# NSA compression MLP: first layer computed with blocks as the stationary operand, then GELU and a PE transpose back to hidden-major layout

A Trainium2 kernel in raw Bass, reviewed for correctness before it was run.

## The reference

~~~python
import math
import jax, jax.numpy as jnp
from jax import lax
import numpy as np
D_MODEL = 1024
BATCH = 1
SEQ = 256
DEPTH = 2
N_A_LAYERS = DEPTH // 2
N_B_LAYERS = DEPTH - N_A_LAYERS
N_DENSE = (DEPTH + 1) // 2
N_MOE = DEPTH // 2
HGRN_HEADS = 8
HGRN_HEAD_DIM = D_MODEL // HGRN_HEADS
HGRN_CHUNK = 64
NSA_HEADS = 16
NSA_KV_HEADS = 4
NSA_HPG = NSA_HEADS // NSA_KV_HEADS
NSA_HEAD_DIM = D_MODEL // NSA_HEADS
N_BRANCH = 3
CMP_BLOCK = 32
CMP_STRIDE = 16
CMP_HIDDEN = 256
SLC_BLOCK = 64
SLC_TOP = 16
WINDOW = 512
Q_BLOCK = 128
REL_BUCKETS = 32
REL_MAX_DIST = 2048
FFN_DIM = 2816
N_EXPERTS = 8
TOP_K = 2
EXPERT_DIM = 3584
NORM_EPS = 1e-6
NEG_INF = -1e30
FORCE_BONUS = 1e4
kernel_name = "hybrid_hgrn2_nsa_yoco_moe"
def rmsnorm(x, g):
    xf = x.astype(jnp.float32)
    y = xf * lax.rsqrt(jnp.mean(xf * xf, axis=-1, keepdims=True) + NORM_EPS)
    return (y * g.astype(jnp.float32)).astype(x.dtype)
def rel_bucket(dist):
    max_exact = REL_BUCKETS // 2
    d = jnp.maximum(dist, 0)
    large = max_exact + (jnp.log(jnp.maximum(d, 1).astype(jnp.float32) / max_exact)
                         / math.log(REL_MAX_DIST / max_exact) * (REL_BUCKETS - max_exact)).astype(jnp.int32)
    large = jnp.minimum(large, REL_BUCKETS - 1)
    return jnp.where(d < max_exact, d, large)
def masked_softmax(logits, mask):
    p = jax.nn.softmax(jnp.where(mask, logits, NEG_INF), axis=-1)
    return p * mask
def swiglu(x, w_gu, w_down):
    gate, up = jnp.split(x @ w_gu, 2, axis=-1)
    return (jax.nn.silu(gate) * up) @ w_down
def moe_swiglu(xn, w_router, w_gu, w_down):
    logits = (xn @ w_router).astype(jnp.float32)
    top_v, top_i = lax.top_k(logits, TOP_K)
    top_w = jax.nn.softmax(top_v, axis=-1)
    gates = jnp.sum(jax.nn.one_hot(top_i, N_EXPERTS, dtype=jnp.float32) * top_w[..., None], axis=-2)
    out = jnp.zeros(xn.shape, jnp.float32)
    for e in range(N_EXPERTS):
        out = out + gates[..., e:e + 1] * swiglu(xn, w_gu[e], w_down[e]).astype(jnp.float32)
    return out.astype(xn.dtype)
def hgrn2_mixer(xn, w_in, w_out, o_norm_g, lb):
    B, T, D = xn.shape
    H, dh, C = HGRN_HEADS, HGRN_HEAD_DIM, HGRN_CHUNK
    nC = T // C
    q, f, i, g = jnp.split(xn @ w_in, 4, axis=-1)
    fgate = lb + (1.0 - lb) * jax.nn.sigmoid(f.astype(jnp.float32))
    k = 1.0 - fgate
    def chunks(t):
        return t.astype(jnp.float32).reshape(B, nC, C, H, dh).transpose(1, 0, 3, 2, 4)
    qc, kc, vc = chunks(q), chunks(k), chunks(i)
    bc = jnp.cumsum(chunks(jnp.log(fgate)), axis=3)
    tril = jnp.tril(jnp.ones((C, C), bool))
    def step(S, inp):
        qj, kj, vj, bj = inp
        rel = bj[:, :, :, None, :] - bj[:, :, None, :, :]
        dec = jnp.where(tril[:, :, None], jnp.exp(jnp.minimum(rel, 0.0)), 0.0)
        attn = jnp.einsum('bhsud,bhud->bhsu', qj[:, :, :, None, :] * dec, kj)
        o = (jnp.einsum('bhsu,bhue->bhse', attn, vj)
             + jnp.einsum('bhsd,bhde->bhse', qj * jnp.exp(bj), S))
        b_last = bj[:, :, -1, :]
        S = (jnp.exp(b_last)[..., None] * S
             + jnp.einsum('bhud,bhue->bhde', kj * jnp.exp(b_last[:, :, None, :] - bj), vj))
        return S, o
    S0 = jnp.zeros((B, H, dh, dh), jnp.float32)
    _, o = lax.scan(step, S0, (qc, kc, vc, bc))
    o = o.transpose(1, 0, 3, 2, 4).reshape(B, T, H, dh)
    o = rmsnorm(o, o_norm_g).reshape(B, T, D) * jax.nn.silu(g.astype(jnp.float32))
    return o.astype(xn.dtype) @ w_out
def compress_blocks(t, pos, w1, w2):
    B, T, Hk, dh = t.shape
    ch = t.reshape(B, T // CMP_STRIDE, CMP_STRIDE, Hk, dh)
    blocks = jnp.concatenate([ch[:, :-1], ch[:, 1:]], axis=2) + pos[None, None, :, None, :]
    flat = blocks.transpose(0, 1, 3, 2, 4).reshape(B, -1, Hk, CMP_BLOCK * dh)
    return jax.nn.gelu(flat @ w1) @ w2
def nsa_shared_kv(h, kv_norm_g, w_kv, k_norm_g, cmp_pos_k, cmp_w1_k, cmp_w2_k,
                  cmp_pos_v, cmp_w1_v, cmp_w2_v):
    B, T, _ = h.shape
    G, dh = NSA_KV_HEADS, NSA_HEAD_DIM
    kv = (rmsnorm(h, kv_norm_g) @ w_kv).reshape(B, T, N_BRANCH, 2, G, dh)
    k, v = kv[:, :, :, 0], kv[:, :, :, 1]
    k_cmp = rmsnorm(compress_blocks(k[:, :, 0], cmp_pos_k, cmp_w1_k, cmp_w2_k), k_norm_g[0])
    v_cmp = compress_blocks(v[:, :, 0], cmp_pos_v, cmp_w1_v, cmp_w2_v)
    k_slc = rmsnorm(k[:, :, 1], k_norm_g[1])
    k_win = rmsnorm(k[:, :, 2], k_norm_g[2])
    n_sel = T // SLC_BLOCK
    def heads(t):
        return t.transpose(0, 2, 1, 3)
    def blocked(t):
        return heads(t).reshape(B, G, n_sel, SLC_BLOCK, dh)
    def padded(t):
        return jnp.pad(heads(t), ((0, 0), (0, 0), (WINDOW, 0), (0, 0)))
    return (heads(k_cmp), heads(v_cmp), blocked(k_slc), blocked(v[:, :, 1]),
            padded(k_win), padded(v[:, :, 2]))
def nsa_mixer(xn, w_in, w_out, q_norm_g, rel_bias, k_cmp, v_cmp, k_slc, v_slc, k_win, v_win):
    B, T, _ = xn.shape
    G, HP, dh = NSA_KV_HEADS, NSA_HPG, NSA_HEAD_DIM
    n_cmp = k_cmp.shape[2]
    n_sel = T // SLC_BLOCK
    n_top = min(SLC_TOP, n_sel)
    n_qb = T // Q_BLOCK
    f32 = jnp.float32
    proj = xn @ w_in
    q = rmsnorm(proj[..., :NSA_HEADS * dh].reshape(B, T, G, HP, dh), q_norm_g) * (dh ** -0.5)
    q = q.transpose(0, 2, 3, 1, 4)
    gates = jax.nn.sigmoid(proj[..., NSA_HEADS * dh:].astype(f32)).reshape(
        B, T, G, HP, N_BRANCH).transpose(0, 2, 3, 1, 4)
    tb = rel_bias.T.reshape(G, HP, REL_BUCKETS)
    cs = np.arange(n_cmp)[:, None] * CMP_STRIDE
    ss = np.arange(n_sel)[None, :] * SLC_BLOCK
    ov = np.clip(np.minimum(cs + CMP_BLOCK, ss + SLC_BLOCK) - np.maximum(cs, ss), 0, None)
    overlap = jnp.asarray(ov / CMP_BLOCK, dtype=f32)
    cmp_end = jnp.arange(n_cmp, dtype=jnp.int32) * CMP_STRIDE + (CMP_BLOCK - 1)
    blk = jnp.arange(n_sel, dtype=jnp.int32)
    dist_w_np = np.arange(Q_BLOCK)[:, None] + WINDOW - np.arange(Q_BLOCK + WINDOW)[None, :]
    win_mask = jnp.asarray((dist_w_np >= 0) & (dist_w_np < WINDOW))
    bias_w = tb[:, :, rel_bucket(jnp.asarray(dist_w_np, jnp.int32))]
    bi = jnp.arange(B)[:, None, None, None]
    gi = jnp.arange(G)[None, :, None, None]
    gi6 = jnp.arange(G)[None, :, None, None, None, None]
    hi6 = jnp.arange(HP)[None, None, :, None, None, None]
    def block(i):
        s0 = i * Q_BLOCK
        t = s0 + jnp.arange(Q_BLOCK, dtype=jnp.int32)
        qi = lax.dynamic_slice_in_dim(q, s0, Q_BLOCK, axis=3)
        gq = lax.dynamic_slice_in_dim(gates, s0, Q_BLOCK, axis=3)
        dist_c = t[:, None] - cmp_end[None, :]
        lc = jnp.einsum('bghqd,bgnd->bghqn', qi, k_cmp).astype(f32) + tb[:, :, rel_bucket(dist_c)]
        pc = masked_softmax(lc, dist_c >= 0)
        o_cmp = jnp.einsum('bghqn,bgnd->bghqd', pc, v_cmp.astype(f32))
        imp = jnp.einsum('bghqn,ns->bgqs', pc, overlap)
        cur = (t // SLC_BLOCK)[:, None]
        forced = (blk[None, :] == 0) | (blk[None, :] == cur) | (blk[None, :] == cur - 1)
        causal = blk[None, :] * SLC_BLOCK <= t[:, None]
        score = jnp.where(causal, imp + jnp.where(forced, FORCE_BONUS, 0.0), NEG_INF)
        _, top_i = lax.top_k(score, n_top)
        ks = k_slc[bi, gi, top_i]
        vs = v_slc[bi, gi, top_i]
        pos = top_i[..., None] * SLC_BLOCK + jnp.arange(SLC_BLOCK, dtype=jnp.int32)
        dist_s = t[None, None, :, None, None] - pos
        ls = (jnp.einsum('bghqd,bgqnsd->bghqns', qi, ks).astype(f32)
              + tb[gi6, hi6, rel_bucket(dist_s)[:, :, None]])
        ps = masked_softmax(ls.reshape(B, G, HP, Q_BLOCK, n_top * SLC_BLOCK),
                            (dist_s >= 0).reshape(B, G, 1, Q_BLOCK, n_top * SLC_BLOCK))
        o_slc = jnp.einsum('bghqm,bgqmd->bghqd', ps,
                           vs.reshape(B, G, Q_BLOCK, n_top * SLC_BLOCK, dh).astype(f32))
        kw = lax.dynamic_slice_in_dim(k_win, s0, Q_BLOCK + WINDOW, axis=2)
        vw = lax.dynamic_slice_in_dim(v_win, s0, Q_BLOCK + WINDOW, axis=2)
        kpos = s0 - WINDOW + jnp.arange(Q_BLOCK + WINDOW, dtype=jnp.int32)
        lw = jnp.einsum('bghqd,bgkd->bghqk', qi, kw).astype(f32) + bias_w
        pw = masked_softmax(lw, win_mask & (kpos >= 0)[None, :])
        o_win = jnp.einsum('bghqk,bgkd->bghqd', pw, vw.astype(f32))
        return gq[..., 0:1] * o_cmp + gq[..., 1:2] * o_slc + gq[..., 2:3] * o_win
    outs = lax.map(block, jnp.arange(n_qb, dtype=jnp.int32))
    o = outs.transpose(1, 0, 4, 2, 3, 5).reshape(B, T, NSA_HEADS * dh)
    return o.astype(xn.dtype) @ w_out
def setup_inputs(seed: int = 0) -> dict:
    key = jax.random.key(seed)
    ks = jax.random.split(key, 32)
    f32 = jnp.float32
    H, dh, G = NSA_HEADS, NSA_HEAD_DIM, NSA_KV_HEADS
    def nrm(k, shape, fan_in):
        return jax.random.normal(k, shape, f32) * fan_in ** -0.5
    def gain(k, shape):
        return 1.0 + 0.02 * jax.random.normal(k, shape, f32)
    return {
        'x': jax.random.normal(ks[0], (BATCH, SEQ, D_MODEL), f32),
        'norm_mix_g': gain(ks[1], (DEPTH, D_MODEL)),
        'norm_ffn_g': gain(ks[2], (DEPTH, D_MODEL)),
        'a_w_in': nrm(ks[3], (N_A_LAYERS, D_MODEL, 4 * D_MODEL), D_MODEL),
        'a_w_out': nrm(ks[4], (N_A_LAYERS, D_MODEL, D_MODEL), D_MODEL),
        'a_onorm_g': gain(ks[5], (N_A_LAYERS, HGRN_HEAD_DIM)),
        'lb_param': 0.1 * jax.random.normal(ks[6], (DEPTH, D_MODEL), f32),
        'kv_norm_g': gain(ks[7], (D_MODEL,)),
        'w_kv': nrm(ks[8], (D_MODEL, N_BRANCH * 2 * G * dh), D_MODEL),
        'k_norm_g': gain(ks[9], (N_BRANCH, dh)),
        'cmp_pos_k': 0.02 * jax.random.normal(ks[10], (CMP_BLOCK, dh), f32),
        'cmp_w1_k': nrm(ks[11], (CMP_BLOCK * dh, CMP_HIDDEN), CMP_BLOCK * dh),
        'cmp_w2_k': nrm(ks[12], (CMP_HIDDEN, dh), CMP_HIDDEN),
        'cmp_pos_v': 0.02 * jax.random.normal(ks[13], (CMP_BLOCK, dh), f32),
        'cmp_w1_v': nrm(ks[14], (CMP_BLOCK * dh, CMP_HIDDEN), CMP_BLOCK * dh),
        'cmp_w2_v': nrm(ks[15], (CMP_HIDDEN, dh), CMP_HIDDEN),
        'b_w_in': nrm(ks[16], (N_B_LAYERS, D_MODEL, H * dh + N_BRANCH * H), D_MODEL),
        'b_w_out': nrm(ks[17], (N_B_LAYERS, H * dh, D_MODEL), H * dh),
        'b_qnorm_g': gain(ks[18], (N_B_LAYERS, dh)),
        'rel_bias': 0.2 * jax.random.normal(ks[19], (REL_BUCKETS, H), f32),
        'ffn_w_gu': nrm(ks[20], (N_DENSE, D_MODEL, 2 * FFN_DIM), D_MODEL),
        'ffn_w_down': nrm(ks[21], (N_DENSE, FFN_DIM, D_MODEL), FFN_DIM),
        'moe_router': nrm(ks[22], (N_MOE, D_MODEL, N_EXPERTS), D_MODEL),
        'moe_w_gu': nrm(ks[23], (N_MOE, N_EXPERTS, D_MODEL, 2 * EXPERT_DIM), D_MODEL),
        'moe_w_down': nrm(ks[24], (N_MOE, N_EXPERTS, EXPERT_DIM, D_MODEL), EXPERT_DIM),
    }
def reference(x, norm_mix_g, norm_ffn_g, a_w_in, a_w_out, a_onorm_g, lb_param,
              kv_norm_g, w_kv, k_norm_g, cmp_pos_k, cmp_w1_k, cmp_w2_k,
              cmp_pos_v, cmp_w1_v, cmp_w2_v, b_w_in, b_w_out, b_qnorm_g, rel_bias,
              ffn_w_gu, ffn_w_down, moe_router, moe_w_gu, moe_w_down):
    lower_bounds = jnp.cumsum(jax.nn.softmax(lb_param.astype(jnp.float32), axis=0), axis=0)
    h = x
    shared = None
    for l in range(DEPTH):
        hn = rmsnorm(h, norm_mix_g[l])
        if l < N_A_LAYERS:
            mix = hgrn2_mixer(hn, a_w_in[l], a_w_out[l], a_onorm_g[l], lower_bounds[l])
        else:
            if l == N_A_LAYERS:
                shared = nsa_shared_kv(h, kv_norm_g, w_kv, k_norm_g, cmp_pos_k, cmp_w1_k, cmp_w2_k,
                                       cmp_pos_v, cmp_w1_v, cmp_w2_v)
            j = l - N_A_LAYERS
            mix = nsa_mixer(hn, b_w_in[j], b_w_out[j], b_qnorm_g[j], rel_bias, *shared)
        h = h + mix
        hn = rmsnorm(h, norm_ffn_g[l])
        if l % 2 == 0:
            h = h + swiglu(hn, ffn_w_gu[l // 2], ffn_w_down[l // 2])
        else:
            h = h + moe_swiglu(hn, moe_router[l // 2], moe_w_gu[l // 2], moe_w_down[l // 2])
    return h
_drawn_inputs = setup_inputs
def setup_inputs(seed=0):
    import zlib
    import numpy as np
    out = dict(_drawn_inputs(seed))
    spreads = {}
    factors = {'kv_norm_g': 5.87,
     'k_norm_g': 4.062,
     'cmp_pos_k': 22.76,
     'cmp_pos_v': 35.645,
     'b_qnorm_g': 3.703}
    for name, (base, spread) in spreads.items():
        noise = np.random.default_rng([zlib.crc32(name.encode()), seed]).standard_normal(out[name].shape)
        drawn = base * np.exp(spread * noise) if base else spread * noise
        out[name] = __import__('jax').numpy.asarray(drawn.astype(out[name].dtype))
    for name, factor in factors.items():
        out[name] = (out[name] * factor).astype(out[name].dtype)
    return out
~~~

## The kernel before

This version passed the check below.

Parts that the change does not touch are left out, as marked.

~~~python
import math
from contextlib import ExitStack
import numpy as np
import concourse.bass as bass
from concourse import mybir
F32 = mybir.dt.float32
F32R = mybir.dt.float32r
I32 = mybir.dt.int32
U32 = mybir.dt.uint32
ALU = mybir.AluOpType
ACT = mybir.ActivationFunctionType
AX = mybir.AxisListType
P = 128
D = 1024
KC = D // P
T = 256
TT = T // P
BANKS = 8
RING, SLOT = 6, 2048
PAIRS = 3
HEADS_A = 8
CH = 32
NCH = T // CH
MID = CH // 2 - 1
FFN = 2816
FK = FFN // P
HB, G, HP, DH = 16, 4, 4, 64
ORDER = tuple(reversed(range(TT)))
CMP, STRIDE, HID = 32, 16, 256
NCMP = T // STRIDE - 1
BUCKETS, MAXDIST = 32, 2048
NEG = -1e30
E, ED = 8, 3584
EK = ED // P
TILE = 128
TURNS = -(-T // TILE)
ITEMS = 16
assert E + 2 * T // TILE < ITEMS and TURNS == 2
WIDE = 1024
WIDTHS = [WIDE] * (ED // WIDE) + [ED % WIDE]
TILES = len(WIDTHS)
BANKS_OF = [w // 512 for w in WIDTHS]
GU_CHUNKS = [w * KC // SLOT for w in WIDTHS]
DN_CHUNKS = [w * D // P // SLOT for w in WIDTHS]
LAST = TILES - 1
# ... lines 46 to 48 left out
ITEM = tile_chunks("gate", 0) + tile_chunks("up", 0)
# ... lines 50 to 52 left out
PER_ITEM = len(ITEM)
HIDDEN = sum(BANKS_OF)
TURN_AT = {("gate", j + 1, 1): j for j in range(LAST - 1)}
TURN_AT[("gate", LAST, 1)] = LAST - 1
TURN_AT[("dn", LAST - 1, 1)] = LAST
GATHER_AT = {("dn", LAST - 1, 2): 0, ("dn", LAST - 1, 3): 1}
LAG = 3
assert PER_ITEM % RING == 0 and PER_ITEM % PAIRS == 0
EPS = 1e-6
HTOK = (4, 5, 0, 1)
# ... lines 63 to 68 left out
def constants():
    p = np.arange(P)
    c = {}
    c["ident"] = np.eye(P)
    c["ones"] = np.ones((P, P))
    c["halves"] = (p[:, None] // DH == p[None, :] // DH)
    c["before"] = (p[:, None] < p[None, :])
    c["causal"] = (p[:, None] // CH == p[None, :] // CH) & (p[:, None] <= p[None, :])
    c["restart"] = np.tile(np.arange(T)[None, :] % CH != 0, (P, 1))
    c["slots"] = np.tile(np.arange(TILE)[None, :], (P, 1))
    c["experts"] = np.tile(np.arange(E)[None, :], (P, 1))
    c["items"] = np.tile(np.repeat(np.arange(ITEMS), TURNS * E)[None, :], (P, 1))
    c["cand_e"] = np.tile((np.arange(TURNS * E) % E)[None, :], (P, 1))
    c["cand_at"] = np.tile((np.arange(TURNS * E) // E * TILE)[None, :], (P, 1))
    c["seen"] = (p[:, None] + P * np.arange(TT)[None, :]) >= CMP - 1
    return {k: v.astype(np.float32) for k, v in c.items()}
def layout(c):
# ... lines 86 to 96 left out
ROW_MIX, ROW_FFN, ROW_KV, ROW_LB = 0, 2 * KC, 4 * KC, 5 * KC
ROW_O, ROW_Q, ROW_K, ROW_POS = 7 * KC, 7 * KC + 1, 7 * KC + 2, 7 * KC + 5
ROWS = ROW_POS + 2 * CMP * DH // P
def job_table():
# ... lines 101 to 129 left out
    turn[0] = 0
    for b in range(4):
        job(("osum", b))
    for b in range(4):
        job(("mixA", b))
    job(("sum", 1))
    for j in range(FFN // 256):
        job(("ga", j), 2 * (j % 2))
        job(("up", j), 2 * (j % 2) + 1)
    job(("biasw",), 0)
    for b in range(4):
        job(("down", b), 4 + b)
    turn[0] = 0
    job(("sum", 2))
    for b in range(2):
        job(("kv0", b))
    for br in (1, 2):
        job(("k", br))
        job(("v", br))
        job(("ksum", br))
    for b in range(4):
        job(("qB", b))
    for b in range(4):
        job(("qsum", b))
    for s in range(2):
        job(("hid", s))
    job(("gate",))
    job(("kc",))
    job(("vc",))
    job(("kcsum",))
    for tt in ORDER:
        for par in range(2):
            job(("LC", tt, par), 7 - par)
    for u in range(TT * HB):
        job(("L", u), u % 2)
        job(("PT", u), 2 + u % 2)
    for n in range(TT * G):
        job(("PCT", n), 4)
    for n in range(TT * 2):
        job(("OT", n), 5 + n % 2)
    turn[0] = 0
    for b in range(4):
        job(("mixB", b))
    job(("logits",), 6)
    for n in range(4):
        job(("htok", n), HTOK[n])
    job(("rank",), 7)
    for n in range(2):
        job(("gather", n), 6 + n)
    base, turns = list(used), {}
    def inner(name, bank):
        turns[name] = (bank, used[bank] - base[bank])
# ... lines 182 to 213 left out
def trunk(nc, ins, out):
    J, JBASE, JTURN, JPER = job_table()
    HALVES, RAW, RAW_BASE, PAIR, PAIR_BASE = stream_table()
    CPOS, CWIDTH = layout(constants())
    ctx = ExitStack()
    with ctx:
        def sb(name, shape, dt=F32):
            return ctx.enter_context(nc.sbuf_tensor(name, shape, dt))
        def sem(name):
            return ctx.enter_context(nc.semaphore(name))
# ... lines 224 to 228 left out
        with nc.sbuf_tensor("silu_g", [P, KC, T], F32) as silu_g:
            pass
        hid = sb("hid", [P, 2, 2, 512], F32R)
        hT = sb("hT", [P, KC, T])
        xn = sb("xn", [P, KC, T])
# ... lines 234 to 241 left out
        AR = 15500
        arena = sb("arena", [P, AR])
        ps = ctx.enter_context(nc.psum_tensor("ps", [P, BANKS, 512], F32))
        scratch = nc.dram_tensor("bias_rows", (P, HB, T + P), F32, kind="Internal")
        rows_set = ctx.enter_context(nc.semaphore("rows_set"))
        item_rows = nc.dram_tensor("item_rows", (E + 2 * T // TILE, TILE, D), F32, kind="Internal")
        def K(name):
            at, n = CPOS[name]
            return const[:, at:at + n]
        def area(at, *shape, parts=P):
            n = int(np.prod(shape))
            assert at + n <= AR, (at, n)
            v = arena[0:parts, at:at + n]
            if len(shape) == 1:
                return v
# ... lines 257 to 264 left out
        FG = area(0, KC, T)
        BC = area(2048, KC, T)
        QM, KM = area(4096, KC, T), area(6144, KC, T)
        QS, KE = area(8192, KC, T), area(10240, KC, T)
        VA = area(12288, TT, D)
        GA = silu_g
        AM = area(0, TT, HEADS_A, P)
        KH = area(2048, TT, HEADS_A, P)
        ST = xn[:, :, :].rearrange("p (s a) t -> p s (a t)", s=2).rearrange("p s (h e) -> p s h e", e=P)
        OA = KE
        VM = area(4096, P // CH, D)
        OSQ, ORS = area(0, TT, HEADS_A, P), QM
        dec = area(14336, KC * NCH)
        lbs = area(14336 + KC * NCH, 3, KC)
        HF = area(0, 2, 512)
        SG = area(1024, 2, 512)
        OH = area(2048, 2 * T, parts=BUCKETS + 1)
        biasrow = area(6400, 2 * T, parts=HB)
        OT = xn
        QT = area(0, KC, T)
        KT = area(2048, 2, G, T)
        raw0 = area(4096, 4, T)
        X2 = area(5120, 2, G, T)
        RC = area(7168, 2, CMP // 2, G * NCMP)
        BD = area(9088, HB, T)
        VB = area(13664, 2, TT, G * DH)
        GH = area(14688, 2, 2, G * NCMP)
        KCT = area(14928, G * NCMP)
        VC = area(14988, G * DH, parts=NCMP)
        gates = area(15244, TT, 3 * HB)
        qsq = silu_g
        KTZ = [KT, silu_g[:, :, :].rearrange("p (b g) t -> p b g t", b=2)]
        ksq = [silu_g[:, 4 + 2 * br:6 + 2 * br, :] for br in range(2)]
        kcsq = area(8192, G * NCMP)
        LB = area(4096, LAG + 1, 2, T)
        PTB = area(6144, 2, 512)
        PC = area(8512, TT, HB, NCMP + 1)
        PCS = area(7168, 3, TT * HB)
        RM = area(7296, TT * HB, 2)
        RS = area(7360, TT * HB, 2)
        RW = area(7424, TT * HB, 2)
        PCT = area(7488, 2, 512, parts=NCMP)
        acc = area(2048, TT, D)
        x_rows, item_x = area(0, TT, D), area(8000, D)
        squares = area(4096, 4, 512)
        tok_ssq, tok_rstd, tok_part = area(11122, 2, TT), area(11126, TT), area(11128, TT)
        xg_hi = x_hi[:, 0:KC * TILE].rearrange("p (c t) -> p c t", c=KC)
        xg_lo = x_lo[:, 0:KC * TILE].rearrange("p (c t) -> p c t", c=KC)
        HM = area(4096, WIDE)
        SU = area(5120, WIDE)
        hid_wide = [hid[:, part, :, :].rearrange("p b n -> p (b n)") for part in range(2)]
        hid_last = [v[:, KC * TILE:KC * TILE + 512] for v in (x_hi, x_lo)]
        yt = area(6144, D)
# ... lines 318 to 375 left out
        stored = sem("stored")
        def free_bank(eng, job):
            b, k = J[job]
            if k:
# ... lines 380 to 395 left out
        DN_ALONE = FFN // 256 - 1
# ... lines 397 to 400 left out
        SPLIT = [n for n in HALVES if n in PAIR]
        PAIR_USER = {m: [n for n in SPLIT if PAIR[n][0] == m] for m in range(PAIRS)}
        def make_hi(eng, name):
            src = raw_arrived(eng, name)
            m, k = PAIR[name]
            if k:
                halves_used(eng, PAIR_USER[m][k - 1])
            eng.activation(w_hi[:, m, :], src, ACT.Copy).then_inc(hi_ready[m], 1)
        def make_lo(eng, name):
            m, k = PAIR[name]
# ... lines 411 to 418 left out
        FIRST_FREE = sorted(range(PAIRS), key=lambda m: SPLIT.index(PAIR_USER[m][-1]))
# ... lines 420 to 429 left out
        FILLS = {}
# ... lines 431 to 434 left out
        ALONE = [m for m in range(PER_ITEM) if m not in FILLS]
# ... lines 436 to 441 left out
        def item_hi(eng, m, i):
            item_arrived(eng, m, i)
            eng.activation(w_hi[:, m % PAIRS, :], ring[:, m % RING, :], ACT.Copy).then_inc(hi_ready[m % PAIRS], 1)
        def item_lo(eng, m, i):
            eng.wait_ge(hi_ready[m % PAIRS], pair_count(m, i) + 1)
# ... lines 447 to 465 left out
        CMP_AT = [2 + HB // 2 * ORDER.index(tt) for tt in range(TT)]
# ... lines 467 to 728 left out
        def heads_out(act, n):
            k = filled(act, ("OT", n))
            tt, j = units[8 * n][0], n % 2
            act.activation(OT[:, 4 * j:4 * j + 4, P * tt:P * tt + P], ps[:, k, :].rearrange("p (c t) -> p c t", c=4),
                           ACT.Copy).then_inc(bank_free[k], 1)
        @block.scalar
        def _(act):
# ... lines 736 to 753 left out
            def x_hi_of(v):
                act.activation(x_hi[:, v[0]], v[1], ACT.Copy).then_inc(x_hi_ready, 1)
            def norm_hi(s):
                for b in range(4):
# ... lines 758 to 785 left out
            for b in range(4):
                k = filled(act, ("i", b))
                act.activation(VA[:, :, 256 * b:256 * b + 256], ps[:, k, :].rearrange("p (a n) -> p a n", a=TT), ACT.Copy).then_inc(bank_free[k], 1)
                refill(make_hi, act, ("i", b))
                v = slice(2 * b, 2 * b + 2)
# ... lines 791 to 810 left out
            for tt in range(TT):
                for a in range(2):
                    k = filled(act, ("KH", tt, a))
                    act.activation(KH[:, tt, 4 * a:4 * a + 4, :], ps[:, k, :].rearrange("p (h d) -> p h d", h=4),
                                   ACT.Copy).then_inc(bank_free[k], 1)
            def chunk_values(gc):
                tt, c = gc // (NCH // TT), gc % (NCH // TT)
# ... lines 818 to 820 left out
                else:
                    filled(act, ("U", c, 1))
                act.activation(VM[r, c, :], VA[r, tt, :], ACT.Copy).then_inc(vm_ready, 1)
            for b in range(4):
                evacuated(act, ("i", b))
            for gc in range(NCH - 1):
                chunk_values(gc)
            for tt in range(TT):
                for a in range(2):
                    k = filled(act, ("O", tt, a))
                    src = ps[:, k, :].rearrange("p (h t) -> p h t", h=4)
                    act.activation(OSQ[:, tt, 4 * a:4 * a + 4, :], src, ACT.Square).then_inc(osq_ready, 1)
                    act.activation(OA[:, 4 * a:4 * a + 4, P * tt:P * tt + P], src, ACT.Copy).then_inc(bank_free[k], 1)
            for b in range(4):
                k = filled(act, ("osum", b))
# ... lines 836 to 848 left out
            for j in range(FFN // 256):
# ... lines 850 to 855 left out
                if j >= 2:
                    halves_used(act, ("dn", j - 2))
                act.activation(hid[:, j % 2, 0, :], HF[:, j % 2, :], ACT.Copy).then_inc(hid_hi, 1)
                refill(make_hi, act, ("up", j))
                if j:
# ... lines 861 to 864 left out
            for b in range(2):
                k = filled(act, ("kv0", b))
                act.activation(raw0[:, 2 * b:2 * b + 2, :], ps[:, k, :].rearrange("p (j t) -> p j t", j=2), ACT.Copy).then_inc(bank_free[k], 1)
                refill(make_hi, act, ("kv0", b))
            for br in (1, 2):
# ... lines 870 to 872 left out
                k = filled(act, ("v", br))
                act.activation(VB[:, br - 1, :, :], ps[:, k, :].rearrange("p (a n) -> p a n", a=TT), ACT.Copy).then_inc(bank_free[k], 1)
                if br == 2:
                    norm_hi(3)
                refill(make_hi, act, ("v", br))
                k = filled(act, ("ksum", br))
                act.activation(ksq[br - 1], ps[:, k, :].rearrange("p (j t) -> p j t", j=2), ACT.Ln, bias=eps[:, :],
                               scale=1.0 / DH).then_inc(bank_free[k], 1)
                evacuated(act, ("ksum", br))
                act.activation(ksq[br - 1], ksq[br - 1], ACT.Exp, scale=-0.5).then_inc(rs_b, 1)
            for b in range(4):
                k = filled(act, ("qB", b))
                if b >= 2:
                    evacuated(act, ("k", b - 1))
                v = ps[:, k, :].rearrange("p (c t) -> p c t", c=2)
                act.activation(QT[:, 2 * b:2 * b + 2, :], v, ACT.Copy)
                act.activation(qsq[:, 2 * b:2 * b + 2, :], v, ACT.Square).then_inc(bank_free[k], 1)
                if b == 0:
                    refill(make_hi, act, ("qB", 0))
            for b in range(4):
                k = filled(act, ("qsum", b))
                act.activation(qsq[:, 2 * b:2 * b + 2, :], ps[:, k, :].rearrange("p (c t) -> p c t", c=2), ACT.Ln, bias=eps[:, :],
                               scale=1.0 / DH).then_inc(bank_free[k], 1)
            for b in range(4):
                evacuated(act, ("qsum", b))
                v = qsq[:, 2 * b:2 * b + 2, :]
                act.activation(v, v, ACT.Exp, scale=-0.5).then_inc(rs_b, 1)
            act.preload_act_table_set("gelu_apprx_tanh_and_others")
            for s in range(2):
                k = filled(act, ("hid", s))
                act.activation(GH[:, s, :, :], ps[:, k, 0:P].rearrange("p (m n) -> p m n", m=2)[:, :, 0:G * NCMP],
                               ACT.Gelu_apprx_tanh).then_inc(bank_free[k], 1)
                if s == 0:
                    for b in (1, 2, 3):
                        refill(make_hi, act, ("qB", b))
            act.preload_act_table_set("natural_log_exp_and_others")
            k = filled(act, ("gate",))
            act.activation(gates, ps[:, k, 0:TT * 3 * HB].rearrange("p (a n) -> p a n", a=TT), ACT.Exp, scale=-1.0).then_inc(bank_free[k], 1)
            k = filled(act, ("kc",))
            act.activation(kcsq, ps[:, k, 0:G * NCMP], ACT.Square).then_inc(sq_b, 1)
            act.activation(KCT, ps[:, k, 0:G * NCMP], ACT.Copy).then_inc(bank_free[k], 1)
            k = filled(act, ("kcsum",))
            act.activation(kcsq, ps[:, k, 0:G * NCMP], ACT.Ln, bias=eps[:, :], scale=1.0 / DH).then_inc(bank_free[k], 1)
            evacuated(act, ("kcsum",))
            act.activation(kcsq, kcsq, ACT.Exp, scale=-0.5).then_inc(rs_b, 1)
            for s in range(len(units) + LAG):
                if s < len(units):
                    w = P * (units[s][0] + 1)
                    act.wait_ge(row_max, s + 1)
                    for br in range(2):
                        v = LB[:, s % (LAG + 1), br, 0:w]
                        act.activation(v, v, ACT.Exp, bias=RM[:, s, br:br + 1], accum_out=RS[:, s, br:br + 1]).then_inc(exp_done, 1)
                if s in CMP_AT:
                    tt = CMP_AT.index(s)
                    act.wait_ge(pc_shift, ORDER.index(tt) + 1)
                    act.activation(PC[:, tt, :, 0:NCMP], PC[:, tt, :, 0:NCMP], ACT.Exp).then_inc(pc_exp, 1)
                if 1 <= s <= len(units):
                    u = s - 1
                    act.wait_ge(weight_ready, u + 1)
                    v = LB[:, u % (LAG + 1), 0, 0:P * (units[u][0] + 1)]
                    act.activation(v, v, ACT.Copy, scale=RW[:, u, 0:1]).then_inc(p_ready, 1)
                if s >= LAG:
                    u = s - LAG
                    n = 2 * (units[u][0] + 1) * P
                    k = filled(act, ("PT", u))
                    if u >= 2:
                        pv_release(act, u - 2)
                    act.activation(PTB[:, u % 2, 0:n], ps[:, k, 0:n], ACT.Copy).then_inc(bank_free[k], 1)
                    if u % 8 == 7 and u > 8:
                        heads_out(act, u // 8 - 1)
            heads_out(act, 3)
# ... lines 944 to 951 left out
            def tokens_copied(n):
                act.activation(acc[:, n // 2, 512 * (n % 2):512 * (n % 2) + 512], ps[:, HTOK[n], :], ACT.Copy).then_inc(bank_free[HTOK[n]], 1)
            for m in FIRST_FREE[0:2]:
                users_done(act, m)
# ... lines 956 to 973 left out
            def gathered_hi(n):
                for c in range(4):
                    at = ROW_FFN + KC + 4 * n + c
                    last = act.activation(xg_hi[:, 4 * n + c, :], ps[:, 6 + n, TILE * c:TILE * c + TILE], ACT.Copy, scale=cols[:, at:at + 1])
                last.then_inc(xg_hi_ready, 1)
            for n in range(2):
# ... lines 980 to 984 left out
            with act.Fori(0, n_items) as i:
                def hidden_hi(j):
                    for n in range(BANKS_OF[j]):
                        b, k = bank_count(("hT", j, n), i)
                        act.wait_ge(bank_full[b], k + 1)
                        dst = hid_wide[0][:, 512 * n:512 * n + 512] if j < LAST else hid_last[0]
                        act.activation(dst, ps[:, b, :], ACT.Copy).then_inc(hid_hi, 1)
                for m, (kind, j, half) in enumerate(ITEM):
                    if m == PER_ITEM - 1:
                        for n in range(2):
                            b, k = bank_count(("y", n), i)
                            act.wait_ge(bank_full[b], k + 1)
                            if n == 0:
                                kept(act, i)
                            act.activation(yt[:, 512 * n:512 * n + 512], ps[:, b, :], ACT.Copy).then_inc(bank_free[b], 1)
                    item_refill_hi(act, m, i)
                    if kind == "gate" and half == GU_CHUNKS[j] - 1:
                        for n in range(BANKS_OF[j]):
                            b, k = bank_count(("gate", j, n), i)
# ... lines 1004 to 1018 left out
        def _(dve):
# ... lines 1020 to 1156 left out
            for j in range(FFN // 256):
# ... lines 1158 to 1164 left out
                dve.wait_ge(hid_hi, j + 1)
                dve.tensor_tensor(hid[:, j % 2, 1, :], HF[:, j % 2, :], hid[:, j % 2, 0, :].bitcast(F32), ALU.subtract).then_inc(hid_lo, 1)
                refill(make_lo, dve, ("up", j))
                if j:
# ... lines 1169 to 1372 left out
        def _(pe):
# ... lines 1374 to 1378 left out
            b = free_bank(pe, ("rows", 0))
            pe.transpose(ps[:, b, 0:2 * KC], rows[0:2 * KC, :], ident[0:2 * KC, 0:2 * KC]).then_inc(bank_full[b], 1)
            for tt in range(TT):
                pe.wait_ge(x_loaded[tt], 16)
# ... lines 1383 to 1403 left out
            def split_product(o, w, x, start, stop, **kw):
                mm(o, w[0], x[0], start, False, **kw)
                mm(o, w[0], x[1], False, False, **kw)
                return mm(o, w[1], x[0], False, stop, **kw)
            def parts(pair, f):
                return [f(v) for v in pair]
            def x_part(c, tokens=slice(0, T)):
                return [v[:, T * c + tokens.start:T * c + tokens.stop] for v in (x_hi, x_lo)]
            x_pieces = [0]
            def project(name, wait_x):
                slot, k = PAIR[name]
                b = free_bank(pe, name)
                def sweep(weights, part, first, final):
                    for m in range(2):
                        for c in range(KC):
                            if wait_x and m == 0 and c % 2 == 0 and weights is w_hi:
                                pe.wait_ge(x_lo_ready if part else x_hi_ready, x_pieces[0] + c // 2 + 1)
                            last = mm(ps[:, b, T * m:T * m + T], weights[:, slot, 256 * c + P * m:256 * c + P * m + P], x_part(c)[part],
# ... lines 1422 to 1426 left out
                pe.wait_ge(lo_ready[slot], k + 1)
                sweep(w_lo, 0, False, True).then_inc(bank_full[b], 1)
                if wait_x:
                    x_pieces[0] += 4
# ... lines 1431 to 1444 left out
            b = free_bank(pe, ("rows", 1))
            pe.transpose(ps[:, b, 0:ROWS], rows[0:ROWS, :], ident[0:ROWS, 0:ROWS]).then_inc(bank_full[b], 1)
            for b in range(1, 4):
                project(("f", b), False)
# ... lines 1449 to 1457 left out
            for tt in range(TT):
                for a in range(2):
                    b = free_bank(pe, ("A", tt, a))
                    for n in range(4):
                        v = (4 * a + n, slice(P * tt, P * tt + P))
                        last = mm(ps[:, b, P * n:P * n + P], KM[:, v[0], v[1]], QM[:, v[0], v[1]], True, True)
                    last.then_inc(bank_full[b], 1)
            for tt in range(TT):
                for a in range(2):
                    b = free_bank(pe, ("KH", tt, a))
                    for n in range(4):
                        last = pe.transpose(ps[:, b, P * n:P * n + P], KE[:, 4 * a + n, P * tt:P * tt + P], ident)
                    last.then_inc(bank_full[b], 1)
            for b in range(4):
                evacuated(pe, ("i", b))
            per = NCH // TT
            for tt in range(TT):
                for a in range(2):
                    evacuated(pe, ("A", tt, a))
                    evacuated(pe, ("KH", tt, a))
                banks = [free_bank(pe, ("O", tt, a)) for a in range(2)]
                for h in range(HEADS_A):
                    mm(ps[:, banks[h // 4], P * (h % 4):P * (h % 4) + P], VA[:, tt, P * h:P * h + P], AM[:, tt, h, :],
                       h % 4 == 0, False, skip_group_check=True)
                for c in range(per):
                    gc = tt * per + c
                    if gc < NCH - 1:
                        pe.wait_ge(vm_ready, gc + 1)
                        for a in range(2):
                            b = free_bank(pe, ("U", gc, a))
                            for n in range(4):
                                h = 4 * a + n
                                last = mm(ps[:, b, P * n:P * n + P], KH[:, tt, h, :], VM[:, c, P * h:P * h + P], True, True)
                            last.then_inc(bank_full[b], 1)
                    if gc >= 1:
                        for a in range(2):
                            evacuated(pe, ("U", gc - 1, a))
                        for h in range(HEADS_A):
                            b = banks[h // 4]
                            at = P * (h % 4) + CH * c
                            last = mm(ps[:, b, at:at + CH], ST[:, gc % 2, h, :], QS[:, h, CH * gc:CH * gc + CH], False,
                                      c == per - 1, skip_group_check=True)
                            if c == per - 1 and h % 4 == 3:
                                last.then_inc(bank_full[b], 1)
                        if c < per - 1:
                            last.then_inc(state_used, 1)
            for b4 in range(4):
                pe.wait_ge(osq_ready, 4)
                b = free_bank(pe, ("osum", b4))
                mm(ps[:, b, :].rearrange("p (h a t) -> p h a t", h=2, a=TT), ones, OSQ.rearrange("p a h t -> p h a t")[:, 2 * b4:2 * b4 + 2], True, True).then_inc(bank_full[b], 1)
            dense("mixA")
            norm_sum(1)
            pe.wait_ge(small_loaded, 16 * 7)
            pe.wait_ge(ones_row, 1)
            def down(j):
                pair = pair_ready(pe, ("dn", j))
                pe.wait_ge(hid_lo, j + 1)
                for k in range(2):
                    first, final = j == 0 and k == 0, j == FFN // 256 - 1 and k == 1
                    h = [hid[:, j % 2, part, T * k:T * k + T] for part in range(2)]
                    for m in range(KC):
                        b = J[("down", m // 2)][0]
                        w = [v[:, D * k + P * m:D * k + P * m + P] for v in pair]
                        last = split_product(ps[:, b, T * (m % 2):T * (m % 2) + T], w, h, first and m % 2 == 0, final, skip_group_check=True)
                        if final and m % 2 == 1:
                            last.then_inc(bank_full[b], 1)
                if j < FFN // 256 - 1:
                    last.then_inc(half_used, 1)
            for n in range(4):
                free_bank(pe, ("down", n))
            for j in range(FFN // 256 + 1):
                if j < FFN // 256:
                    project(("ga", j), j == 0)
                    project(("up", j), False)
                if j:
                    down(j - 1)
            pe.wait_ge(onehot_loaded, 16)
            b = free_bank(pe, ("biasw",))
            mm(ps[0:HB, b, :], tb[:, :], OH[:, 0:2 * T], True, True).then_inc(bank_full[b], 1)
            norm_sum(2)
            project(("kv0", 0), True)
            project(("kv0", 1), False)
            for br in (1, 2):
                project(("k", br), False)
                project_tokens(("v", br))
                pe.wait_ge(sq_b, br)
                b = free_bank(pe, ("ksum", br))
                mm(ps[:, b, :], halves, ksq[br - 1], True, True).then_inc(bank_full[b], 1)
            dense("qB")
            for n in range(4):
                evacuated(pe, ("qB", n))
                b = free_bank(pe, ("qsum", n))
                mm(ps[:, b, :], halves, qsq[:, 2 * n:2 * n + 2, :], True, True).then_inc(bank_full[b], 1)
            for s in range(2):
                pe.wait_ge(rc_ready, G * (s + 1))
                b = free_bank(pe, ("hid", s))
                for half in range(2):
                    w = raw_arrived(pe, ("w1", 2 * s + half)).rearrange("p (k n) -> p k n", n=HID)
                    for m in range(2):
                        for k in range(CMP // 4):
                            last = mm(ps[:, b, 64 * m:64 * m + G * NCMP], w[:, k, P * m:P * m + P], RC[:, s, CMP // 4 * half + k, :],
                                      half == 0 and m == 0 and k == 0, half == 1 and k == CMP // 4 - 1, skip_group_check=True)
                    last.then_inc(w1_used if half == 0 else bank_full[b], 1)
            def cmp_scores(tt, piece):
                pe.wait_ge(norm_b, 5)
                par, first = piece // 2, piece % 2 == 0
                b = free_bank(pe, ("LC", tt, par)) if first else J[("LC", tt, par)][0]
                half = slice(DH * par, DH * par + DH)
                for n in range(0, HB // 4) if first else range(HB // 4, HB // 2):
                    g = (2 * n + par) // HP
                    last = mm(ps[:, b, NCMP * n:NCMP * n + NCMP], QT[half, n, P * tt:P * tt + P],
                              KCT[half, NCMP * g:NCMP * g + NCMP], True, True)
                if not first:
                    last.then_inc(bank_full[b], 1)
            def scores(u):
                tt, h = units[u]
                w = P * (tt + 1)
                b = free_bank(pe, ("L", u))
                for br in range(2):
                    last = mm(ps[:, b, w * br:w * br + w], QT[:, h // 2, P * tt:P * tt + P], KTZ[h % 2][:, br, h // HP, 0:w], True, True)
                last.then_inc(bank_full[b], 1)
            def cmp_turned(n):
                tt, g = units[HP * n][0], n % G
                pe.wait_ge(pc_ready, ORDER.index(tt) + 1)
                b = free_bank(pe, ("PCT", n))
                for hp in range(HP):
                    last = pe.transpose(ps[0:NCMP, b, P * hp:P * hp + P], PC[:, tt, HP * g + hp, 0:NCMP], ident)
                last.then_inc(bank_full[b], 1)
            def turned(u):
                tt = units[u][0]
                pe.wait_ge(p_ready, u + 1)
                pe.wait_ge(p2_ready, u + 1)
                b = free_bank(pe, ("PT", u))
                for br in range(2):
                    for s in range(tt + 1):
                        at = P * ((tt + 1) * br + s)
                        last = pe.transpose(ps[:, b, at:at + P], LB[:, u % (LAG + 1), br, P * s:P * s + P], ident)
                last.then_inc(bank_full[b], 1)
            def values(u):
                tt, h = units[u]
                g, hp, half = h // HP, h % HP, slice(DH * (h % 2), DH * (h % 2) + DH)
                n = u // HP
                if u % 8 == 0:
                    free_bank(pe, ("OT", u // 8))
                b = J[("OT", u // 8)][0]
                evacuated(pe, ("PCT", n))
                evacuated(pe, ("PT", u))
                at = P * (h // 2 % 4)
                o = ps[half, b, at:at + P]
                mm(o, VC[:, DH * g:DH * g + DH], PCT[:, n % 2, P * hp:P * hp + P], True, False)
                for br in range(2):
                    for s in range(tt + 1):
                        at = P * ((tt + 1) * br + s)
                        last = mm(o, VB[:, br, s, DH * g:DH * g + DH], PTB[:, u % 2, at:at + P], False, br == 1 and s == tt)
                last.then_inc(bank_full[b] if u % 8 == 7 else pv_done, 1)
            pe.wait_ge(norm_b, 4)
            pe.wait_ge(keys_copied, 16 * 6)
            pe.wait_ge(keys_zero, 2)
            scores(0)
            b = free_bank(pe, ("gate",))
            for tt in range(TT):
                for k in range(KC):
                    last = mm(ps[:, b, 48 * tt:48 * tt + 48], xn[:, k, P * tt:P * tt + P], w_gate[:, k, :], k == 0, k == KC - 1)
            last.then_inc(bank_full[b], 1)
            evacuated(pe, ("hid", 0))
            b = free_bank(pe, ("kc",))
            for m in range(2):
                last = mm(ps[:, b, 0:G * NCMP], w2[:, 0, m, :, :].rearrange("p a d -> p (a d)"), GH[:, 0, m, :], m == 0, m == 1)
            last.then_inc(bank_full[b], 1)
            evacuated(pe, ("hid", 1))
            b = free_bank(pe, ("vc",))
            for g in range(G):
                for m in range(2):
                    last = mm(ps[0:NCMP, b, DH * g:DH * g + DH], GH[:, 1, m, NCMP * g:NCMP * g + NCMP], w2[:, 1, m, 0, :], m == 0, m == 1)
            last.then_inc(bank_full[b], 1)
            pe.wait_ge(sq_b, 3)
            b = free_bank(pe, ("kcsum",))
            mm(ps[:, b, 0:G * NCMP], halves, kcsq, True, True).then_inc(bank_full[b], 1)
            evacuated(pe, ("vc",))
            for br in (1, 2):
                evacuated(pe, ("v", br))
            for s in range(len(units) + LAG + 1):
                if s < len(units):
                    if s:
                        scores(s)
                    for tt in range(TT):
                        for piece in range(4):
                            if s == max(CMP_AT[tt] - 3 + piece, 0):
                                cmp_scores(tt, piece)
                    if s % HP == HP - 1:
                        cmp_turned(s // HP)
                if LAG <= s < len(units) + LAG:
                    turned(s - LAG)
                if s > LAG:
# ... lines 1652 to 1654 left out
            def logits(ks):
                b = J[("logits",)][0]
                for k in ks:
                    if k % 2 == 0:
                        evacuated(pe, ("mixB", k // 2))
                    for tt in range(TT):
                        last = mm(ps[:, b, E * tt:E * tt + E], hT[:, k, P * tt:P * tt + P], w_router[:, k, :],
                                  k == 0 and tt == 0, k == KC - 1 and tt == TT - 1, skip_group_check=True)
                return last
            def residual_turned(half):
                for n in (half, half + 2):
                    b = free_bank(pe, ("htok", n))
                    for c in range(4):
                        last = pe.transpose(ps[:, b, P * c:P * c + P], hT[:, 4 * half + c, P * (n // 2):P * (n // 2) + P], ident)
                    last.then_inc(bank_full[b], 1)
            for n in range(3):
                project(("mixB", n), n == 0)
            pe.wait_ge(router_scaled, 1)
            free_bank(pe, ("logits",))
            logits(range(KC // 2))
            residual_turned(0)
# ... lines 1676 to 1678 left out
            pe.wait_ge(mask_ready, 1)
            b = free_bank(pe, ("rank",))
            mm(ps[:, b, 0:2 * E], K("before"), mask, True, False, skip_group_check=True)
            mm(ps[:, b, E:3 * E].rearrange("p (a e) -> p a e", e=E), ones, mask[:, 0:1, :].to_broadcast([P, 2, E]), False, False, skip_group_check=True)
            mm(ps[:, b, 2 * E:3 * E], ones, mask[:, 1, :], False, True, skip_group_check=True).then_inc(bank_full[b], 1)
            def gather(n):
                b = 6 + n
# ... lines 1686 to 1691 left out
            for n in range(2):
                evacuated(pe, ("htok", n))
                evacuated(pe, ("htok", n + 2))
                free_bank(pe, ("gather", n))
                gather(n)
            pe.wait_ge(counted, 1)
            n_items = pe.value_load(route[0:1, ITEMS:ITEMS + 1], min_val=E, max_val=ITEMS - 1)
            with pe.Fori(0, n_items) as i:
# ... lines 1700 to 1714 left out
                def turned_hidden(j):
                    for n in range(BANKS_OF[j]):
                        out_of_psum(("up", j, n))
                        b = free(("hT", j, n))
                        for c in range(4):
                            at = 512 * n + P * c
                            last = pe.transpose(ps[:, b, P * c:P * c + P], HM[:, at:at + P], ident)
                        last.then_inc(bank_full[b], 1)
                def down_chunk(m, j, q):
# ... lines 1724 to 1783 left out
_OUT = (1, T, D)
def kernel(**inputs):
# ... lines 1786 to 1794 left out
    for name, a in given.items():
        arrays[f"in_{name}"] = a
        ins[name] = nc.dram_tensor(f"in_{name}", a.shape, _mybir.dt.from_np(a.dtype), kind="ExternalInput").ap()
    out = nc.dram_tensor("out", _OUT, _mybir.dt.from_np(_np.dtype("float32")), kind="ExternalOutput").ap()
# ... lines 1799 to 1802 left out
~~~

## The change

The first layer of the key/value compression MLP used each 128x128 weight piece as the stationary operand and streamed only 60 columns of blocks. The change makes the 60 blocks (`RC`) stationary and streams all 256 hidden columns, which halves the matmul count. GELU now writes a block-major buffer `by_block`. Two PE transposes per branch then restore the hidden-major `GH` that the second layer reads, with new bank jobs `hidT` placed so that the turns overlap the other branch and the gate projection.

~~~diff
--- before.py
+++ after.py
@@ -150,11 +150,13 @@
     for b in range(4):
         job(("qB", b))
     for b in range(4):
         job(("qsum", b))
-    for s in range(2):
-        job(("hid", s))
+    job(("hid", 0))
+    job(("hid", 1))
+    job(("hidT", 0))
     job(("gate",))
+    job(("hidT", 1))
     job(("kc",))
     job(("vc",))
     job(("kcsum",))
     for tt in ORDER:
@@ -288,8 +290,9 @@
         RC = area(7168, 2, CMP // 2, G * NCMP)
         BD = area(9088, HB, T)
         VB = area(13664, 2, TT, G * DH)
         GH = area(14688, 2, 2, G * NCMP)
+        by_block = area(4608, 2, HID, parts=G * NCMP)
         KCT = area(14928, G * NCMP)
         VC = area(14988, G * DH, parts=NCMP)
         gates = area(15244, TT, 3 * HB)
         qsq = silu_g
@@ -896,19 +899,24 @@
             for b in range(4):
                 evacuated(act, ("qsum", b))
                 v = qsq[:, 2 * b:2 * b + 2, :]
                 act.activation(v, v, ACT.Exp, scale=-0.5).then_inc(rs_b, 1)
+            def turned_copied(s):
+                k = filled(act, ("hidT", s))
+                act.activation(GH[:, s, :, :], ps[:, k, 0:P].rearrange("p (m n) -> p m n", m=2)[:, :, 0:G * NCMP],
+                               ACT.Copy).then_inc(bank_free[k], 1)
             act.preload_act_table_set("gelu_apprx_tanh_and_others")
             for s in range(2):
                 k = filled(act, ("hid", s))
-                act.activation(GH[:, s, :, :], ps[:, k, 0:P].rearrange("p (m n) -> p m n", m=2)[:, :, 0:G * NCMP],
-                               ACT.Gelu_apprx_tanh).then_inc(bank_free[k], 1)
+                act.activation(by_block[:, s, :], ps[0:G * NCMP, k, 0:HID], ACT.Gelu_apprx_tanh).then_inc(bank_free[k], 1)
                 if s == 0:
                     for b in (1, 2, 3):
                         refill(make_hi, act, ("qB", b))
+                    turned_copied(0)
             act.preload_act_table_set("natural_log_exp_and_others")
             k = filled(act, ("gate",))
             act.activation(gates, ps[:, k, 0:TT * 3 * HB].rearrange("p (a n) -> p a n", a=TT), ACT.Exp, scale=-1.0).then_inc(bank_free[k], 1)
+            turned_copied(1)
             k = filled(act, ("kc",))
             act.activation(kcsq, ps[:, k, 0:G * NCMP], ACT.Square).then_inc(sq_b, 1)
             act.activation(KCT, ps[:, k, 0:G * NCMP], ACT.Copy).then_inc(bank_free[k], 1)
             k = filled(act, ("kcsum",))
@@ -1547,18 +1555,25 @@
             for n in range(4):
                 evacuated(pe, ("qB", n))
                 b = free_bank(pe, ("qsum", n))
                 mm(ps[:, b, :], halves, qsq[:, 2 * n:2 * n + 2, :], True, True).then_inc(bank_full[b], 1)
+            def first_layer_turned(s):
+                evacuated(pe, ("hid", s))
+                b = free_bank(pe, ("hidT", s))
+                for m in range(2):
+                    last = pe.transpose(ps[:, b, 64 * m:64 * m + G * NCMP], by_block[:, s, P * m:P * m + P], ident[0:G * NCMP, 0:G * NCMP])
+                last.then_inc(bank_full[b], 1)
             for s in range(2):
                 pe.wait_ge(rc_ready, G * (s + 1))
                 b = free_bank(pe, ("hid", s))
                 for half in range(2):
                     w = raw_arrived(pe, ("w1", 2 * s + half)).rearrange("p (k n) -> p k n", n=HID)
-                    for m in range(2):
-                        for k in range(CMP // 4):
-                            last = mm(ps[:, b, 64 * m:64 * m + G * NCMP], w[:, k, P * m:P * m + P], RC[:, s, CMP // 4 * half + k, :],
-                                      half == 0 and m == 0 and k == 0, half == 1 and k == CMP // 4 - 1, skip_group_check=True)
+                    for k in range(CMP // 4):
+                        last = mm(ps[0:G * NCMP, b, 0:HID], RC[:, s, CMP // 4 * half + k, :], w[:, k, :],
+                                  half == 0 and k == 0, half == 1 and k == CMP // 4 - 1)
                     last.then_inc(w1_used if half == 0 else bank_full[b], 1)
+                    if s == 1 and half == 0:
+                        first_layer_turned(0)
             def cmp_scores(tt, piece):
                 pe.wait_ge(norm_b, 5)
                 par, first = piece // 2, piece % 2 == 0
                 b = free_bank(pe, ("LC", tt, par)) if first else J[("LC", tt, par)][0]
@@ -1618,14 +1633,15 @@
             for tt in range(TT):
                 for k in range(KC):
                     last = mm(ps[:, b, 48 * tt:48 * tt + 48], xn[:, k, P * tt:P * tt + P], w_gate[:, k, :], k == 0, k == KC - 1)
             last.then_inc(bank_full[b], 1)
-            evacuated(pe, ("hid", 0))
+            first_layer_turned(1)
+            evacuated(pe, ("hidT", 0))
             b = free_bank(pe, ("kc",))
             for m in range(2):
                 last = mm(ps[:, b, 0:G * NCMP], w2[:, 0, m, :, :].rearrange("p a d -> p (a d)"), GH[:, 0, m, :], m == 0, m == 1)
             last.then_inc(bank_full[b], 1)
-            evacuated(pe, ("hid", 1))
+            evacuated(pe, ("hidT", 1))
             b = free_bank(pe, ("vc",))
             for g in range(G):
                 for m in range(2):
                     last = mm(ps[0:NCMP, b, DH * g:DH * g + DH], GH[:, 1, m, NCMP * g:NCMP * g + NCMP], w2[:, 1, m, 0, :], m == 0, m == 1)
~~~

## The check

The check is the build for the chip, then a run in the instruction-level simulator with its race detector on. The run must end, and the outputs must be finite and agree with the reference within bounds. The ways it can end:

A. it passes
B. a data race: two accesses to the same memory (SBUF, PSUM or DRAM) that nothing orders, a PSUM bank conflict among them
C. a semaphore race: a wait that different increments can meet, or an increment or clear that is not ordered with a wait and can change what the wait sees
D. deadlock or hang: instructions wait on each other for ever, whether the build finds the cycle, the simulator stops, or the run times out
E. NaN or inf turns up in an output or on the way
F. wrong values: finite, but they differ from the reference by more than the check allows
G. a read of memory that was never written or still holds another tile's data, or an access out of bounds
H. the build refuses the kernel: no space, an operand or instruction that the hardware rules do not allow, or a check of the builder such as low-precision accumulation
I. the chip stops the program with an error

## The review, before the run

**PSUM bank turns (highest risk).** The PSUM uses around this change are jobs, with bank and turn fixed by the order of `job()` calls. `free_bank` takes `b, k = J[job]` and, if `k` is non-zero, evidently waits for that many releases of the bank. The body of `job` is not shown, but resets such as `turn[0] = 0` and the fixed banks around them fit a plain rotation over 8 banks.

Counting from `turn[0] = 0; job(("sum", 2))`:
- `sum` 0; `kv0` 1, 2; `k`, `v`, `ksum` for branch 1: 3, 4, 5; for branch 2: 6, 7, 0.
- `qB` 1, 2, 3, 4; `qsum` 5, 6, 7, 0.
- Before the change: `hid` 1, 2; `gate` 3; `kc` 4; `vc` 5; `kcsum` 6.
- After the change: `hid` 1, 2; `hidT 0` 3; `gate` 4; `hidT 1` 5; `kc` 6; `vc` 7; `kcsum` 0.

`job(("L", u), u % 2)` pins `("L", 0)` to bank 0, and it is registered after `kcsum`. Previously its predecessor on bank 0 was `("qsum", 3)`. Now it is `("kcsum",)`, so its turn is one higher.

PE does not issue in that order. It runs `scores(0)` before `b = free_bank(pe, ("gate",))`, and the `kcsum` matmul comes later still, after `gate`, `kc` and `vc`. `scores(0)` therefore waits at `free_bank(pe, ("L", u))` for a release that follows a matmul further down the same PE stream. `bank_free[0]` stops one short after ACT's `Ln` for `("qsum", 3)`.

ACT meanwhile finishes `hid 1` and stops at `filled(act, ("gate",))`. It cannot reach the `kcsum` `Ln` that would raise `bank_free[0]`. This is a closed cycle, with no timing dependence.

**`by_block` storage.** It covers 4608..5120, which is `raw0[:, 2:4]` (the raw values) and `LB` slot 1.
- Against `LB`: slot 1 is first written for unit 1. `scores(1)` follows `evacuated(pe, ("hidT", 1))`, so the transposes have finished reading. Slot 0 ends at 4608, so unit 0 does not touch the buffer.
- Against `raw0`: ACT writes `by_block[:, 0]` once `("hid", 0)` is filled, and PE waited only `rc_ready >= 4` for that. Any reader of `raw0[:, 2:4]` that serves branch 1 must be ordered before this, by that wait or by another path. One candidate is `evacuated(act, ("k", b - 1))`, if the engine that frees `k` builds `RC` first. The builder is not shown, so a race remains possible here, and it would come earlier than the stall.

**Other edges.**
- ACT writes `by_block`, then releases `hid`; `first_layer_turned` starts with `evacuated(pe, ("hid", s))`. Safe.
- `GH` is now released through `hidT`, and both consumers wait on `("hidT", 0)` and `("hidT", 1)`. Safe.
- `first_layer_turned(0)` runs inside the open `hid 1` accumulation, but in bank 3 against bank 2. The Trainium skill's PSUM page limits the clearing to the written bank and quadrants, so the partial sum survives.
- ACT refills `qB` 1..3 before `turned_copied(0)`, so the weight stream is not held up by the new wait.

**Shapes and numerics.** `RC[:, s, k, :]` is [128, 60] and `w[:, k, :]` is [128, 256], giving [60, 256], which fits one bank. The 16 matmuls have one start and one stop. The transposes take [60, 128] with a 60x60 identity to [128, 60] at columns 0 and 64, and the copy skips columns 60..63. The contraction is unchanged, so values should agree.

**Least trusted:** `scores(0)` ahead of `gate`, now that two extra rotating jobs have moved `kcsum` onto bank 0.

A 6%, B 9%, C 1%, D 80%, E 1%, F 1%, G 1%, H 1%, I 0%
Forecast: D.

## The result

The version deadlocked.

~~~text
DeadlockException: Deadlock detected!
simulate(): machine quiescent with 70 timeline(s) still parked — deadlock:
  core 0 I-1024: parked on SemWait { wait: SyncWait { sync_type: semaphore, id: 195, ant_name: Some("weight_ready"), wait_mode: sem_ge_imm, wait_value: Some(1), wait_reg: None }, receive_overhead_ns: 35 }
  core 0 I-1026: parked on DeviceAcquire { device: Engine { engine: Pool, component: WAIT_STAGE }, role: OTHER, parts: DeviceParts { mask: 65535, mode: 0 } }
  core 0 I-1028: parked on DeviceAcquire { device: Engine { engine: Pool, component: WAIT_STAGE }, role: OTHER, parts: DeviceParts { mask: 65535, mode: 0 } }
  core 0 I-1030: parked on DeviceAcquire { device: Engine { engine: Pool, component: WAIT_STAGE }, role: OTHER, parts: DeviceParts { mask: 65535, mode: 0 } }
  core 0 I-1032: parked on DeviceAcquire { device: Engine { engine: Pool, component: WAIT_STAGE }, role: OTHER, parts: DeviceParts { mask: 65535, mode: 0 } }
  core 0 I-1034: parked on DeviceAcquire { device: Engine { engine: Pool, component: WAIT_STAGE }, role: OTHER, parts: DeviceParts { mask: 65535, mode: 0 } }
  core 0 I-1036: parked on DeviceAcquire { device: Engine { engine: Pool, component: WAIT_STAGE }, role: OTHER, parts: DeviceParts { mask: 65535, mode: 0 } }
  core 0 I-1038: parked on DeviceAcquire { device: Engine { engine: Pool, component: WAIT_STAGE }, role: OTHER, parts: DeviceParts { mask: 65535, mode: 0 } }
  core 0 I-1040: parked on DeviceAcquire { device: Engine { engine: Pool, component: WAIT_STAGE }, role: OTHER, parts: DeviceParts { mask: 65535, mode: 0 } }
  core 0 I-1048: parked on DeviceAcquire { device: Engine { engine: Pool, component: ISSUE_QUEUE }, role: OTHER, parts: DeviceParts { mask: 65535, mode: 0 } }
  core 0 I-1804: parked on SemWait { wait: SyncWait { sync_type: semaphore, id: 105, ant_name: Some("bank_full4"), wait_mode: sem_ge_imm, wait_value: Some(12), wait_reg: None }, receive_overhead_ns: 8 }
  core 0 I-1806: parked on DeviceAcquire { device: Engine { engine: Activation, component: WAIT_STAGE }, role: OTHER, parts: DeviceParts { mask: 65535, mode: 0 } }
  core 0 I-1808: parked on DeviceAcquire { device: Engine { engine: Activation, component: WAIT_STAGE }, role: OTHER, parts: DeviceParts { mask: 65535, mode: 0 } }
  core 0 I-1809: parked on DeviceAcquire { device: Engine { engine: Activation, component: WAIT_STAGE }, role: OTHER, parts: DeviceParts { mask: 65535, mode: 0 } }
  core 0 I-1811: parked on DeviceAcquire { device: Engine { engine: Activation, component:
~~~

## The repair

A later version passed the same check. Against the failing version:

~~~diff
--- before.py
+++ after.py
@@ -145,23 +145,22 @@
         job(("kv0", b))
     for br in (1, 2):
         job(("k", br))
         job(("v", br))
         job(("ksum", br))
     for b in range(4):
         job(("qB", b))
     for b in range(4):
         job(("qsum", b))
-    job(("hid", 0))
-    job(("hid", 1))
-    job(("hidT", 0))
+    for s in range(2):
+        job(("hid", s))
+        job(("hidT", s), 7)
     job(("gate",))
-    job(("hidT", 1))
     job(("kc",))
     job(("vc",))
     job(("kcsum",))
     for tt in ORDER:
         for par in range(2):
             job(("LC", tt, par), 7 - par)
     for u in range(TT * HB):
         job(("L", u), u % 2)
         job(("PT", u), 2 + u % 2)
~~~

## Why

**Cause.** The two new rotating jobs move `("kcsum",)` onto bank 0, ahead of a user of that bank which the tensor engine serves earlier.

`job()` without a bank takes the next bank in rotation. Its body is left out, but counting from `turn[0] = 0` and `job(("sum", 2))` gives:

- Before the change: `hid` 1 and 2, `gate` 3, `kc` 4, `vc` 5, `kcsum` 6.
- After it: `hid` 1 and 2, `hidT 0` 3, `gate` 4, `hidT 1` 5, `kc` 6, `vc` 7, `kcsum` 0.

`job(("L", u), u % 2)` pins `("L", 0)` to bank 0 and is registered after `kcsum`. The use just before it on bank 0 used to be `("qsum", 3)`. Now it is `kcsum`.

**Order on the tensor engine.** The waiter comes first in code: `scores(0)`, whose `b = free_bank(pe, ("L", u))` needs the release of `kcsum`. Below it in the same stream come the `gate` matmuls, `first_layer_turned(1)`, `kc`, `vc`, and then the `kcsum` matmul.

ACT releases `kcsum` only after `k = filled(act, ("kcsum",))`, so after that matmul. The wait therefore stands in front of the work that would satisfy it, whatever the timing.

**How the message arises.** ACT finishes the `hid 1` GELU and reaches `k = filled(act, ("gate",))`. The `gate` matmuls sit behind `scores(0)`, so ACT parks. The tool shows a wait on `bank_full4` with an Activation queue behind it, which agrees with `gate` on bank 4 by the count above.

The wait for `weight_ready` at 1, with a Pool queue behind it, agrees with unit 0 never getting its scores.

**Repair.** The line `job(("hidT", s), 7)` removes the fault. The pinned jobs take no turn in the rotation, so `gate`, `kc`, `vc` and `kcsum` return to 3, 4, 5 and 6. `("L", 0)` again follows `("qsum", 3)`, which ACT's `Ln` releases without needing anything after `scores(0)`.

Bank 7 then carries `("qsum", 2)`, `hidT 0`, `hidT 1`, and later the `LC` jobs with `par` 0. This agrees with the order of issue:

- The tensor engine turns branch 0 inside the `hid 1` loop and branch 1 after `gate`.
- ACT runs `turned_copied(0)` before it waits for `gate`, so `hidT 1` gets its bank.
- `cmp_scores` comes after `kcsum` in the tensor engine's stream.

This is a cure: the cyclic order is gone and no wait was weakened.

Writing `hid` and `hidT` in one loop, and moving `hidT 1` above `gate`, matters little once bank 7 is fixed. `hidT 0` still precedes `hidT 1`, and `hid` keeps banks 1 and 2. Pinning alone, in the failing version's job order, should serve as well (not run). Moving `scores(0)` below the `kcsum` matmul would also break the cycle (not run), at the cost of the overlap.

**Not settled.** The printed message is cut off before any line that identifies the tensor engine's wait, so its place at `scores(0)` comes from code order and bank counts. The value 12 cannot be recounted, because part of the job table is left out. That a pinned job takes no turn is inferred from the repaired version passing: if the two pinned jobs took turns, the count would put `kcsum` on bank 0 again.

## On a chip

A chip would hang as well: the wait in `scores(0)` can be met only after a matmul later in the same stream has run, and the Trainium skill's TensorE page ("TensorE: Matmul & The Clock Gate") says matmuls stay in program order, with only weight loads pulled ahead. The skill's "Debugging Trainium Hangs" names an unsatisfiable set of semaphore waits as a cause of hangs. This rests on those pages and the code; no chip run is shown.

## The review in hindsight

The review was right, and for the right cause. The deciding step was to recount the rotation after the insertion, find `kcsum` on bank 0, and set that beside the pin `job(("L", u), u % 2)` and the early `scores(0)`: "PE does not issue in that order." It also placed `gate` on bank 4 and foresaw ACT stopped at `filled(act, ("gate",))`; the tool's `bank_full4` agrees.

The doubt about `by_block` over `raw0` was fairly left open, since the lines that build `RC` are left out. The repair does not touch `by_block`, and that version passed with the race detector on, so the run gives no support to a race there.

There is no real flaw in the argument. ACT's stop is a consequence: the tensor engine's stream alone already waits for its own later work.

## What to carry to other kernels

When a job is inserted into a table that deals out banks in rotation, recount the bank of every later rotating job up to the next reset, not only the bank of the new one. Then, for each bank, compare the order of registration with the order in which the producing engine issues the work and the order in which the consuming engines release it. A use issued before another use of the same bank that is registered ahead of it waits for work behind it in the same stream. Here the new jobs were pinned to a bank whose registration order matches the issue order, which by the count leaves the rest of the rotation as it was, and that version passed; the pinned bank needs the same comparison.
